# A change to a kernel

A Trainium2 kernel in raw Bass. Each change is traced through the code before it is run; then its result is given, and at the end why.

## The inputs

From the reference program:

~~~python
D_MODEL = 1024
BATCH = 1
SEQ = 512
DEPTH = 1
HEAD_DIM = 64
DIL_GROUPS = ((128, 1), (512, 4), (2048, 16))
DIL_HEADS_PER_GROUP = 4
N_DIL_HEADS = DIL_HEADS_PER_GROUP * len(DIL_GROUPS)
N_SB_HEADS = 8
DIL_WIDTH = N_DIL_HEADS * HEAD_DIM
DIL_OUT_WIDTH = DIL_HEADS_PER_GROUP * HEAD_DIM
SB_WIDTH = N_SB_HEADS * HEAD_DIM
D_FF = 4 * D_MODEL
BLOCK = 128
RMS_EPS = 1e-6
NEG_INF = -1e30
IN_COLS = 3 * DIL_WIDTH + 3 * SB_WIDTH + 2 * D_MODEL
SPLITS = (DIL_WIDTH, 2 * DIL_WIDTH, 3 * DIL_WIDTH,
          3 * DIL_WIDTH + SB_WIDTH, 3 * DIL_WIDTH + 2 * SB_WIDTH, 3 * DIL_WIDTH + 3 * SB_WIDTH,
          3 * DIL_WIDTH + 3 * SB_WIDTH + D_MODEL)
CHUNK = 64
N_META = 16
EPS = 1e-6
POOL_WIDTH = 512
POOL_GROUPS = 4
POOL_GROUP_DIM = POOL_WIDTH // POOL_GROUPS
POOL_WINDOWS = (2, 4, 8, 16)
GLA_HEADS = 4
GLA_DK = 64
GLA_DV = 128
GLA_KEY = GLA_HEADS * GLA_DK
GLA_VAL = GLA_HEADS * GLA_DV
GLA_GATE_RANK = 16
GLA_TAU = 16.0
D_FF_2 = 4 * D_MODEL
def setup_inputs(seed=0):
    out = dict(first_inputs(seed))
    for name, value in second_inputs(seed + 1).items():
        if name != "x":
            out[name + "_2"] = value
    return out
def setup_inputs(seed=0):
    import zlib
    import numpy as np
    out = dict(_drawn_inputs(seed))
    spreads = {}
    factors = {'norm_mix_g': 4.122,
     'b_gate': 8.0,
     'b_gate_2': 3.797,
     'gla_norm_2': 4.107,
     'norm_mlp_g': 4.287}
    for name, (base, spread) in spreads.items():
        noise = np.random.default_rng([zlib.crc32(name.encode()), seed]).standard_normal(out[name].shape)
        drawn = base * np.exp(spread * noise) if base else spread * noise
        out[name] = __import__('jax').numpy.asarray(drawn.astype(out[name].dtype))
    for name, factor in factors.items():
        out[name] = (out[name] * factor).astype(out[name].dtype)
    return out
~~~

## The kernel

This version passes the check below. Parts that the changes do not touch are left out, as marked.

~~~python
from contextlib import ExitStack
import concourse.bass as bass
from concourse import mybir
F32 = mybir.dt.float32
F32R = mybir.dt.float32r
I32 = mybir.dt.int32
BF16 = mybir.dt.bfloat16
U32 = mybir.dt.uint32
ALU = mybir.AluOpType
ACT = mybir.ActivationFunctionType
AX_X = mybir.AxisListType.X
P = 128
DM = 1024
KT = DM // P
S1 = 512
META = 16
S2 = META + S1
ONE, ALL, REAL = 1, 2, 3
# ... lines 19 to 36 left out
G_MLP, G_FIN, G_MIX2, G_FFN2, G_FIN2, B_GATE, B_GATE2, POOL_SC, GLA_G, G_MIX, NVEC = (
# ... lines 38 to 47 left out
N_MIX, N_MERGE, N_MLP, N_HID = 0, 8, 16, 24
# ... lines 49 to 127 left out
def build(nc, d):
# ... lines 129 to 134 left out
    def weight_view(name, at, kt, cols):
        if name == "pool_mix":
            return d["w_pool_mix_2"][0].rearrange("g c e -> c g e")
        if name in ("mlp_out", "mlp_out_2"):
            c, i = at
            w = d["w_mlp_out" if name == "mlp_out" else "w_ff2_2"][0]
            return w[c * DM:(c + 1) * DM, i * 256:(i + 1) * 256].rearrange("(k p) n -> p k n", p=P)
        w = d[{"w_in": "w_in", "w_up_dil": "w_up_dil", "w_up_sb": "w_up_sb", "w_out": "w_out",
               "mlp_in": "w_mlp_in", "w_in_2": "w_in_2", "pool_out": "w_pool_out_2",
               "gla_out": "w_gla_out_2", "w_out_2": "w_out_2", "mlp_in_2": "w_ff1_2"}[name]][0]
        return w[:, at:at + cols].rearrange("(k p) n -> p k n", p=P)
    ctx = ExitStack()
    with ctx:
        def sb(name, shape, dt=F32):
            return ctx.enter_context(nc.sbuf_tensor(name, shape, dt))
        def sem(name):
            return ctx.enter_context(nc.semaphore(name))
        X = sb("X", [P, KT, S2])
        Ah, Al = sb("Ah", [P, KT, S2], F32R), sb("Al", [P, KT, S2], F32R)
        Bh, Bl = sb("Bh", [P, KT, S2], F32R), sb("Bl", [P, KT, S2], F32R)
        raw = sb("raw", [P, 2, 2 * DM])
        wh, wl = sb("wh", [P, 2, DM], F32R), sb("wl", [P, 2, DM], F32R)
# ... lines 157 to 161 left out
        vecT = sb("vecT", [P, NVEC])
# ... lines 163 to 170 left out
        ps = ctx.enter_context(nc.psum_tensor("ps", [P, 8, 512], F32))
# ... lines 172 to 194 left out
        Vs = [SQ[:, :, :].rearrange("p a b -> p (a b)")[:, 0:DM].rearrange("p (c x) -> p c x", c=4),
              F[:, :, :].rearrange("p a b -> p (a b)")[:, 0:DM].rearrange("p (c x) -> p c x", c=4)]
# ... lines 197 to 219 left out
        apad = region(12160, 2, S2)
        G2 = region(14208, 2, S1)
        reset = region(14208, PADL)
        UU = region(15232, 2, S2)
        E2 = lr = region(16288, S2)
        v2 = region(16816, 4, PADL)
        ma = region(15232, 8, S1)
        SQ2, SS2 = region(8576, 2, S1), region(9600, S2)
        gain2 = region(10128, KT)
        meta2 = region(10136, KT, META)
        msq = region(10264, KT, META)
        wsum = SQ
# ... lines 232 to 245 stand in the diff
        f_ready, hi_split, act_ready = sem("f_ready"), sem("hi_split"), sem("act_ready")
        sq_ready, ss_done = sem("sq_ready"), sem("ss_done")
        stat_done, ms_ready, sqrt_ready, rstd_ready = (
            sem("stat_done"), sem("ms_ready"), sem("sqrt_ready"), sem("rstd_ready"))
        consts_ready, pool_step = sem("consts_ready"), sem("pool_step")
        di_ready, dist_step = sem("di_ready"), sem("dist_step")
        bias_ready = sem("bias_ready")
        gain_psum, gain_ready, late_scaled = sem("gain_psum"), sem("gain_ready"), sem("late_scaled")
        vec_psum, vec_ready, halfb_ready = sem("vec_psum"), sem("vec_ready"), sem("halfb_ready")
        xt_psum, xt_copied, meta_psum, meta_copied = (
            sem("xt_psum"), sem("xt_copied"), sem("meta_psum"), sem("meta_copied"))
        vtrans_done, vnat_copied = sem("vtrans_done"), sem("vnat_copied")
        gate_done = sem("gate_done")
        scores_done, logits_done, max_done, negmax_ready, probs_ready = (
            sem("scores_done"), sem("logits_done"), sem("max_done"), sem("negmax_ready"), sem("probs_ready"))
        pt_psum, pt_copied, pv_done, rden_done, p_norm = (
            sem("pt_psum"), sem("pt_copied"), sem("pv_done"), sem("rden_done"), sem("p_norm"))
        oa_hi, oa_ready, vs_landed = sem("oa_hi"), sem("oa_ready"), sem("vs_landed")
        sb_scores, sb_rest, sb_take, sb_scan, sb_probs = (
            sem("sb_scores"), sem("sb_rest"), sem("sb_take"), sem("sb_scan"), sem("sb_probs"))
        restart_ready, futureb_ready = sem("restart_ready"), sem("futureb_ready")
        sb_pt_psum, sb_pt_copied, sb_pv = sem("sb_pt_psum"), sem("sb_pt_copied"), sem("sb_pv")
        ob_hi, ob_ready = sem("ob_hi"), sem("ob_ready")
        gain2_ready, meta_sum, meta_hi, meta_split = (
            sem("gain2_ready"), sem("meta_sum"), sem("meta_hi"), sem("meta_split"))
        sq2_ready, ss2_done, sqrt1_ready, ms1_step = (
            sem("sq2_ready"), sem("ss2_done"), sem("sqrt1_ready"), sem("ms1_step"))
        x_normed = sem("x_normed")
        zeros2_ready = sem("zeros2_ready")
        gu_psum, u_ready, u_abs, u_exp, u_ln, la_ready, bs_ready, ebe_ready = (
            sem("gu_psum"), sem("u_ready"), sem("u_abs"), sem("u_exp"), sem("u_ln"), sem("la_ready"),
            sem("bs_ready"), sem("ebe_ready"))
        vr_psum, vr_copied = sem("vr_psum"), sem("vr_copied")
        d_ready, d_abs, d_exp, qk_ready, mm_done, sc_done = (
            sem("d_ready"), sem("d_abs"), sem("d_exp"), sem("qk_ready"), sem("mm_done"), sem("sc_done"))
        kn_psum, kn_copied, kv_psum, st_done = sem("kn_psum"), sem("kn_copied"), sem("kv_psum"), sem("st_done")
        o_step, o_sq, o_ms, o_sqrt, o_rstd, o_copied, o_turned = (
            sem("o_step"), sem("o_sq"), sem("o_ms"), sem("o_sqrt"), sem("o_rstd"), sem("o_copied"),
            sem("o_turned"))
        win_done = sem("win_done")
        silu_tanh, silu_done = sem("silu_tanh"), sem("silu_done")
        y_ready, y_psum, y_copied, y_low, y_high, out_done = (
            sem("y_ready"), sem("y_psum"), sem("y_copied"), sem("y_low"), sem("y_high"), sem("out_done"))
        def dense_psum(t, kind):
            if kind == ONE:
                return ps[:, t % 2, :]
            bank = 2 * ((t + 1) % 2)
            if kind == REAL:
                return ps[:, bank, :]
            return ps[:, bank:bank + 2, 0:HALF2]
# ... lines 296 to 304 left out
        def width(kind):
            return S2 if kind == ALL else S1
        def raw_half(p_slot, half, kt, n):
            return raw[:, p_slot, 0:kt * n * P].rearrange("p (k n) -> p k n", k=kt)[
                :, :, half * P:(half + 1) * P]
        def raw_slab(t):
            p, half, kt, n = slab[t]
# ... lines 312 to 321 stand in the diff
            return ap.rearrange("p (n c r) -> p n r c", n=4, c=4)
        def by_class(ap):
            return ap.rearrange("p (c i) -> p i c", c=4)
        def oa_bank(k):
            return 7 - k % 2
# ... lines 327 to 351 left out
        NORMED, HIDDEN = {ONE: (Bh, Bl), REAL: (Ah, Al)}, {ONE: (Ah, Al), REAL: (Bh, Bl)}
        MLPS = {ONE: (T_MLP, N_HID, first_mlp), REAL: (T2_MLP, N2_HID, second_mlp)}
        block = ctx.enter_context(nc.Block())
        @block.sync
        def _(sp):
            def load_x(i):
                at = slice(i * 256, (i + 1) * 256)
                sp.dma_start(xnat[:, :, at], d["x"][0].rearrange("(a p) d -> p a d", p=P)[:, :, at])\
                  .then_inc(x_in[i], 16)
            def params():
                row = 0
                for name, n in (("norm_mlp_g", 8), ("norm_final_g", 8), ("norm_mix_2", 8),
# ... lines 364 to 366 left out
                    sp.dma_start(vrow[row:row + n, :], v.rearrange("(a b) -> a b", b=P)).then_inc(params_in, 16)
                    row += n
                sp.dma_start(mnat[0:META, :], d["meta_tokens_2"]).then_inc(params_in, 16)
                for i in range(2):
                    sp.dma_start(wgu[16 * i:16 * i + 16, :], d["w_gate_up_2"][0]).then_inc(params_in, 16)
            def load(p):
                name, at, kt, n, t = loads[p]
                if p >= 2:
                    sp.wait_ge(lo_ready, loads[p - 2][4] + loads[p - 2][3])
                view = weight_view(name, at, kt, n * P)
                sp.dma_start(raw[:, p % 2, 0:kt * n * P].rearrange("p (k n) -> p k n", k=kt), view)\
                  .then_inc(w_landed[p % 2], 16)
            def mlp_loads(which, w1, w2):
                t0, _, p0 = MLPS[which]
                with sp.Fori(0, CHUNKS - 1) as c:
                    for i in range(8):
                        sp.wait_ge(lo_ready, t0 + 16 * c + 2 * i - 2)
                        if i < 4:
                            src = w1[:, bass.ds(c * DM + i * 256, 256)]
                        else:
                            src = w2[bass.ds(c * DM, DM), (i - 4) * 256:(i - 3) * 256]
# ... lines 388 to 399 stand in the diff
                load(p)
            sp.wait_ge(vnat_copied, 6)
            for n in range(2):
                w = 32 * (n + 1)
                for g in (1, 2):
                    sp.dma_start(Vs[n][(g - 1) * w:g * w, :, :], Vna[0:w, :, g * 256:(g + 1) * 256])\
# ... lines 406 to 408 left out
            mlp_loads(ONE, d["w_mlp_in"][0], d["w_mlp_out"][0])
# ... lines 410 to 414 left out
            for a in range(4):
                sp.wait_ge(y_low, a + 1)
                sp.wait_ge(y_high, a + 1)
                sp.dma_start(d["out"][0, a * P:(a + 1) * P, :], ON[:, a, :]).then_inc(out_done, 16)
            sp.wait_ge(out_done, 64)
        @block.gpsimd
        def _(pool):
            step = 0
            def after(ins):
                nonlocal step
                step += 1
                ins.then_inc(pool_step, 1)
                pool.wait_ge(pool_step, step)
            after(pool.memset(ident[:, :], 0.0))
# ... lines 429 to 438 stand in the diff
                pool.iota(DI0[rows, :], pattern=[[-1, 256]], base=P + c, channel_multiplier=4).then_inc(di_ready, 1)
                pool.wait_ge(di_ready, 2 * c + 1)
                pool.iota(DI4[rows, :], pattern=[[-1, 128]], base=96, channel_multiplier=1).then_inc(di_ready, 1)
                pool.wait_ge(di_ready, 2 * c + 2)
            pool.tensor_copy(identb[:, :], ident[:, :]).then_inc(futureb_ready, 1)
# ... lines 444 to 446 left out
            def add_squares(norm, kind):
                w = width(kind)
                pool.wait_ge(stat_done, norm)
                for m in range(KT - 1):
                    f = 8 * (norm - 1) + m
                    pool.wait_ge(sq_ready, f + 1)
                    if m == 0:
                        pool.tensor_copy(SS[:, 0:w], SQ[:, f % 2, 0:w]).then_inc(ss_done, 1)
# ... lines 455 to 461 stand in the diff
                    v = masks[64 * h:64 * h + 64, i, :].rearrange("p (a b) -> p a b", b=b)
                    after(pool.affine_select(out=v, in_=v, compare_op=ALU.is_ge, fill=0.0, base=0,
                                             pattern=[[-b, CH // b], [0, b]], channel_multiplier=1))
                    after(pool.affine_select(out=v, in_=v, compare_op=ALU.is_ge, fill=0.0, base=b - 1,
# ... lines 466 to 469 left out
            add_squares(1, ONE)
            pool.wait_ge(act_ready, N_MERGE + 8)
# ... lines 472 to 477 left out
            g2 = vecT[:, G_MIX2:G_MIX2 + KT]
            pool.tensor_tensor(gain2, vecT[:, G_FIN:G_FIN + KT], g2, ALU.mult)
            pool.tensor_tensor(meta2, X[:, :, 0:META], g2.unsqueeze(2).to_broadcast([P, KT, META]), ALU.mult)\
                .then_inc(gain2_ready, 1)
            after(pool.tensor_tensor(msq, X[:, :, 0:META], X[:, :, 0:META], ALU.mult))
            after(pool.tensor_tensor(msq[:, 0:4, :], msq[:, 0:4, :], msq[:, 4:8, :], ALU.add))
            after(pool.tensor_tensor(msq[:, 0:2, :], msq[:, 0:2, :], msq[:, 2:4, :], ALU.add))
            pool.tensor_tensor(SS2[:, 0:META], msq[:, 0, :], msq[:, 1, :], ALU.add).then_inc(meta_sum, 1)
            pool.wait_ge(stat_done, 2)
            for m in range(KT - 1):
# ... lines 488 to 495 left out
                if m == 0:
                    pool.tensor_copy(SS2[:, META:S2], SQ2[:, 0, :]).then_inc(ss2_done, 1)
                else:
                    pool.wait_ge(ss2_done, m)
                    pool.tensor_tensor(SS2[:, META:S2], SS2[:, META:S2], SQ2[:, m % 2, :], ALU.add)\
                        .then_inc(ss2_done, 1)
            done = 0
            for g in range(4):
# ... lines 504 to 509 left out
                for k in range(g + 1):
                    s = 2 ** k
                    nxt = wsum[:, k % 2, 0:S2]
                    lo = 2 * s - 1 if k < g else META
                    pool.tensor_tensor(nxt[:, lo:], cur[:, lo:], cur[:, lo - s:S2 - s], ALU.add)\
                        .then_inc(win_done, 1)
                    done += 1
                    pool.wait_ge(win_done, done)
                    cur = nxt
            add_squares(3, REAL)
            add_squares(4, REAL)
# ... lines 521 to 528 stand in the diff
                p, half, kt, n = slab[t]
                if half == 0:
                    act.wait_ge(w_landed[p % 2], 16 * (p // 2 + 1))
                if t >= 2:
                    act.wait_ge(slab_done, t - 1)
                if t == T2_LR:
                    act.activation(lr_slab(0), raw_slab(t)[:, :, 0:16], ACT.Copy).then_inc(hi_ready, 1)
                else:
                    act.activation(w_slab(wh, t % 2, kt), raw_slab(t), ACT.Copy).then_inc(hi_ready, 1)
            def split(n, dst, src):
                act.wait_ge(f_ready, staged(n))
                act.activation(dst, src, ACT.Copy).then_inc(hi_split, 1)
            def square(norm, m, kind):
# ... lines 542 to 544 left out
                src = X[:, m, S2 - width(kind):S2]
                act.activation(SQ[:, f % 2, 0:width(kind)], src, ACT.Square).then_inc(sq_ready, 1)
            def feed(norm, n, m, col, kind, dst=None, ready=None):
                if ready is not None:
                    ready()
                if m == KT - 1:
                    square(norm, m, kind)
                act.activation((Ah if dst is None else dst)[:, m, 0:width(kind)], X[:, m, S2 - width(kind):S2],
                               ACT.Copy, scale=vecT[:, col + m:col + m + 1]).then_inc(hi_split, 1)
                if m < KT - 1:
                    square(norm, m, kind)
# ... lines 556 to 562 left out
            def mlp_chunk(which, c, last):
                t0, n0, p0 = MLPS[which]
                w = width(which)
                for j in range(16):
                    t = t0 + j
                    def weights():
                        if last and j >= 14:
                            convert(t + 16 * c + 2)
                        else:
                            i = (j + 2) // 2
                            if j % 2 == 0:
                                act.wait_ge(w_landed[(p0 + i) % 2], (p0 + i) // 2 * 16 + 16 + 64 * c)
                            act.wait_ge(slab_done, t + 16 * c + 1)
                            act.activation(w_slab(wh, t % 2, KT), raw_half((p0 + i) % 2, j % 2, KT, 2), ACT.Copy)\
                               .then_inc(hi_ready, 1)
                    if j < 7:
                        weights()
                    if j < 8:
                        act.wait_ge(f_ready, staged(n0) + 8 * c + j)
                        act.activation(HIDDEN[which][0][:, j, 0:w], F[:, (n0 + j) % 2, 0:w], ACT.Copy)\
                           .then_inc(hi_split, 1)
                    elif last:
                        m = j - 8
                        act.wait_ge(evac_done, t + 16 * c + 1)
                        square(2 if which == ONE else 4, m, which)
                        if which == ONE:
                            x = X[:, m, META:S2]
# ... lines 590 to 593 left out
                            act.activation(SQ2[:, m % 2, :], x, ACT.Square, scale=vecT[:, G_FIN + m:G_FIN + m + 1])\
                               .then_inc(sq2_ready, 1)
                            act.activation(Bh[:, m, META:S2], x, ACT.Copy, scale=gain2[:, m:m + 1])\
                               .then_inc(hi_split, 1)
                            if m == 0:
                                act.activation(Bh[:, :, 0:META], meta2, ACT.Copy).then_inc(meta_hi, 1)
                        else:
                            act.activation(Y[:, m, :], X[:, m, META:S2], ACT.Copy,
                                           scale=vecT[:, G_FIN2 + m:G_FIN2 + m + 1]).then_inc(y_ready, 1)
                            if m == 4:
                                act.wait_ge(y_psum, 4)
                                for a in range(4):
                                    act.activation(ON[:, a, 0:512], ps[:, Y_BANKS[a], :], ACT.Copy)\
                                       .then_inc(y_copied, 1)
                    if j >= 7:
                        weights()
            def mlp(which):
                with act.Fori(0, CHUNKS - 1) as c:
                    mlp_chunk(which, c, False)
                mlp_chunk(which, CHUNKS - 1, True)
            act.preload_act_table(ACT.Sqrt)
# ... lines 615 to 649 stand in the diff
                act.wait_ge(vtrans_done, i + 1)
                act.activation(dst, ps[:, 6 + i % 2, :].rearrange("p (a b) -> p a b", a=4), ACT.Copy)\
                   .then_inc(vnat_copied, 1)
            for t in range(T_QKV_A + 3, T_GATE_A):
                convert(t + 1)
                if t == T_QKV_A + 9:
                    act.wait_ge(vec_ready, 1)
                    act.activation(halfb[:, :], vecT[:, B_GATE:B_GATE + 16], ACT.Copy, scale=0.5)\
# ... lines 658 to 661 left out
            convert(T_GATE_A + 1)
# ... lines 663 to 673 left out
            def dil_copy(u):
# ... lines 675 to 679 left out
                act.activation(PT[:, :, 0:ncol], ps[:, 4:6, 0:ncol], ACT.Copy).then_inc(pt_copied, 1)
            def dil_scale(u):
# ... lines 682 to 684 left out
                for b in range(2):
                    x = 2 * u + b
                    act.activation(Lg[u % 2][:, b, 0:ncol], Lg[u % 2][:, b, 0:ncol], ACT.Copy,
                                   scale=stat[:, 3, x:x + 1]).then_inc(p_norm, 1)
            def oa_hi_copy(k):
                act.wait_ge(pv_done, 2 * k + 2)
                act.activation(oa_view(Bh, 3 - k), oT_view(k), ACT.Copy).then_inc(oa_hi, 1)
            for u in range(DIL_STEPS):
                if u >= 1:
                    convert(T_GATE_A + u + 1)
# ... lines 695 to 721 left out
            def sb_copy(w):
# ... lines 723 to 726 left out
                act.activation(PTb[:, :, 0:nk], ps[:, 4:6, 0:nk], ACT.Copy).then_inc(sb_pt_copied, 1)
            def ob_hi_copy(k):
                n = 3 - k
                act.wait_ge(sb_pv, 4 * k + 4)
                act.activation(Bh[:, 2:6, n * P:(n + 1) * P],
                               ps[:, ob_bank(n), :].rearrange("p (a b) -> p a b", a=4), ACT.Copy).then_inc(ob_hi, 1)
# ... lines 733 to 751 left out
            for m in range(KT):
                if m >= 1:
                    convert(T_OUT + m + 1)
                feed(1, N_MLP + m, m, G_MLP, ONE, Bh, lambda: act.wait_ge(evac_done, T_OUT + m + 1))
# ... lines 756 to 774 left out
            def job(what):
# ... lines 776 to 778 left out
                elif kind == "v_rows":
# ... lines 780 to 784 left out
                    if h == 3:
                        act.wait_ge(vr_psum, 5)
                        act.activation(Vn[0:CH, 4, :], ps[0:CH, 6, :], ACT.Copy).then_inc(vr_copied, 1)
# ... lines 788 to 802 left out
                elif kind == "unit_mm":
                    y = what[1]
                    if U_END <= y < U_START:
                        j = y - U_END
                        act.wait_ge(kn_psum, j + 1)
                        act.activation(Kn[:, j, :], ps[:, 6 + j, :], ACT.Copy).then_inc(kn_copied, 1)
# ... lines 809 to 830 left out
            def evac(t):
# ... lines 832 to 845 left out
                elif T2_GO <= t < T2_OUT:
                    n = N2_M + t - T2_GO
                    if t == T2_GO:
                        act.wait_ge(slab_done, T2_GO)
# ... lines 850 to 862 left out
            for m in range(KT):
                convert(T2_OUT + m + 1)
                feed(3, N2_FFN + m, m, G_FFN2, REAL, Ah, lambda: act.wait_ge(evac_done, T2_OUT + m + 1))
# ... lines 866 to 876 left out
        def _(dve):
            def convert(t):
                if t >= T_END:
                    return
                kt = slab[t][2]
                dve.wait_ge(hi_ready, t + 1)
                if t == T2_LR:
                    dve.tensor_tensor(lr_slab(16), raw_slab(t)[:, :, 0:16], lr_slab(0), ALU.subtract)\
                       .then_inc(lo_ready, 1)
                else:
                    dve.tensor_tensor(w_slab(wl, t % 2, kt), raw_slab(t), w_slab(wh, t % 2, kt), ALU.subtract)\
                       .then_inc(lo_ready, 1)
            def split(n, lo, src, hi):
                dve.wait_ge(hi_split, n + 1)
                dve.tensor_tensor(lo, src, hi, ALU.subtract).then_inc(act_ready, 1)
# ... lines 892 to 897 left out
            def feed(norm, n, m, col, kind, hi=None, lo=None):
                w = width(kind)
                hi, lo = (Ah, Al) if hi is None else (hi, lo)
                if m == KT - 1 and norm >= 1:
                    add_square(norm, m, kind)
                dve.wait_ge(hi_split, n + 1)
                dve.scalar_tensor_tensor(out=lo[:, m, 0:w], in0=X[:, m, S2 - w:S2], scalar=vecT[:, col + m:col + m + 1],
                                         in1=hi[:, m, 0:w], op0=ALU.mult, op1=ALU.subtract).then_inc(act_ready, 1)
            def stats(norm):
                dve.wait_ge(stat_done, norm + 1)
                dve.tensor_scalar(RS[:, 0:S1], ps[:, 7, :], 1.0 / DM, EPS, ALU.mult, ALU.add).then_inc(ms_ready, 1)
# ... lines 909 to 911 left out
            def scaled(t, dst, kind, rows=P):
                scale = RS[0:rows, META:S2] if kind == REAL else RS[0:rows, 0:width(kind)]
                dve.wait_ge(slab_done, t + 1)
                dve.tensor_tensor(tokens(dst, kind), dense_psum(t, kind)[0:rows], tokens(scale, kind), ALU.mult)\
                   .then_inc(evac_done, 1)
            def gated(t, no, g, dst, kind):
                dve.wait_ge(slab_done, t + 1)
# ... lines 919 to 921 left out
            def add_half(t, m, kind):
                dve.wait_ge(slab_done, t + 1)
# ... lines 924 to 926 left out
            def add_residual(t, ps_t, m, kind):
                dve.wait_ge(slab_done, t + 1)
                dve.tensor_tensor(X[:, m, META:S2], X[:, m, META:S2], dense_psum(ps_t, kind), ALU.add)\
                   .then_inc(evac_done, 1)
            def mlp_chunk(which, c, last):
                t0, n0, p0 = MLPS[which]
                w = width(which)
                for j in range(16):
                    t = t0 + j
                    def weights():
                        if last and j >= 14:
                            convert(t + 16 * c + 2)
                        else:
                            dve.wait_ge(hi_ready, t + 16 * c + 3)
                            dve.tensor_tensor(w_slab(wl, t % 2, KT), raw_half((p0 + (j + 2) // 2) % 2, j % 2, KT, 2),
                                              w_slab(wh, t % 2, KT), ALU.subtract).then_inc(lo_ready, 1)
                    if j < 7:
                        weights()
                    if j < 8:
                        f = F[:, (n0 + j) % 2, 0:w]
                        dve.wait_ge(slab_done, t + 16 * c + 1)
                        dve.tensor_tensor(f, dense_psum(t, which), RS[:, 0:w], ALU.mult).then_inc(evac_done, 1)
# ... lines 949 to 951 left out
                        dve.wait_ge(hi_split, n0 + 8 * c + (j + 1))
                        dve.tensor_tensor(HIDDEN[which][1][:, j, 0:w], f, HIDDEN[which][0][:, j, 0:w], ALU.subtract)\
                           .then_inc(act_ready, 1)
                    else:
                        add_residual(t + 16 * c, t, j - 8, which)
                        if last:
                            m = j - 8
                            if m == KT - 1:
                                add_square(2 if which == ONE else 4, m, which)
                            if which == ONE:
                                if m == KT - 1:
# ... lines 963 to 965 left out
                                    dve.tensor_tensor(SS2[:, META:S2], SS2[:, META:S2], SQ2[:, m % 2, :], ALU.add)\
                                       .then_inc(ss2_done, 1)
                                dve.wait_ge(hi_split, N2_MIX + m + 1)
                                dve.scalar_tensor_tensor(out=Bl[:, m, META:S2], in0=X[:, m, META:S2],
                                                         scalar=gain2[:, m:m + 1], in1=Bh[:, m, META:S2],
                                                         op0=ALU.mult, op1=ALU.subtract).then_inc(act_ready, 1)
                                if m == 0:
                                    dve.wait_ge(meta_hi, 1)
                                    dve.tensor_tensor(Bl[:, :, 0:META], meta2, Bh[:, :, 0:META], ALU.subtract)\
# ... lines 975 to 981 left out
            def vectors_and_distances():
# ... lines 983 to 1004 left out
                dve.tensor_copy(vecT[:, 0:G_MIX], ps[:, 5, 0:G_MIX]).then_inc(vec_ready, 1)
                dve.wait_ge(meta_psum, 1)
                dve.tensor_copy(X[:, :, 0:META], ps[:, 4, 0:KT * META].rearrange("p (a b) -> p a b", a=KT))\
                   .then_inc(meta_copied, 1)
                dve.wait_ge(vec_ready, 1)
            dve.wait_ge(gain_psum, 1)
            dve.tensor_copy(vecT[:, G_MIX:G_MIX + KT], ps[:, 5, 0:KT]).then_inc(gain_ready, 1)
# ... lines 1012 to 1037 stand in the diff
                    dve.wait_ge(vtrans_done, i - 13)
                dst = qa[:, i, :] if i < 6 else ka[:, i - 6, :] if i < 12 else vt[:, i % 2, :]
                if i < 6:
                    return by_block(dst), src.rearrange("p (n r c) -> p n r c", n=4, c=4)
                if i in (6, 7, 12, 13):
                    return dst, src
                return by_class(dst), src.rearrange("p (i c) -> p i c", c=4)
            for t in (0, 1):
                dve.wait_ge(slab_done, t + 1)
                dve.tensor_copy(*qkv_a(t, dense_psum(t, ONE))).then_inc(evac_done, 1)
                convert(t + 2)
            dve.wait_ge(x_summed, 4)
            dve.tensor_scalar(r_x, stat[:, 4, 4:8], 1.0 / DM, EPS, ALU.mult, ALU.add).then_inc(ms_ready, 1)
# ... lines 1051 to 1062 left out
            for t in range(T_QKV_A + 3, T_GATE_A + 1):
                dve.wait_ge(slab_done, t)
                dst, src = qkv_a(t - 1, dense_psum(t - 1, ONE))
                dve.tensor_tensor(dst, src, qkv_a(t - 1, RS[:, 0:S1])[1], ALU.mult).then_inc(evac_done, 1)
                if t < T_GATE_A:
                    convert(t + 1)
# ... lines 1069 to 1135 left out
            def ob_lo(k):
                n = 3 - k
                dve.wait_ge(ob_hi, k + 1)
                dve.tensor_tensor(Bl[:, 2:6, n * P:(n + 1) * P],
                                  ps[:, ob_bank(n), :].rearrange("p (a b) -> p a b", a=4),
                                  Bh[:, 2:6, n * P:(n + 1) * P], ALU.subtract).then_inc(ob_ready, 1)
# ... lines 1142 to 1157 left out
            for m in range(KT):
# ... lines 1159 to 1161 left out
                if m >= 2:
                    dve.wait_ge(act_ready, n - 1)
# ... lines 1164 to 1178 left out
            def first_stats():
                dve.wait_ge(stat_done, 3)
                dve.tensor_scalar(RS1, ps[:, 7, :], 1.0 / DM, EPS, ALU.mult, ALU.add).then_inc(ms1_step, 1)
                dve.wait_ge(ms1_step, 1)
                dve.tensor_scalar(RS[:, META:S2], RS1, EPS, None, ALU.mult).then_inc(ms1_step, 1)
# ... lines 1184 to 1206 left out
            def evac(t):
# ... lines 1208 to 1211 left out
                elif t < T2_A:
                    dve.wait_ge(slab_done, t + 1)
                    dve.scalar_tensor_tensor(out=q2[:, t - T2_Q, :], in0=dense_psum(t, REAL), scalar=0.125,
                                             in1=RS[:, META:S2], op0=ALU.mult, op1=ALU.mult).then_inc(evac_done, 1)
# ... lines 1216 to 1222 left out
                elif t == T2_PM:
                    dve.wait_ge(slab_done, t + 1)
                    for g in range(4):
                        n = N2_PM + g
                        dve.wait_ge(act_ready, n - 1)
# ... lines 1228 to 1251 left out
                elif t < T2_OUT:
# ... lines 1253 to 1257 left out
                    if m >= 2:
                        dve.wait_ge(act_ready, n - 1)
                    dve.tensor_tensor(f, ma[:, m, :], g, ALU.add).then_inc(f_ready, 1)
            def job(what):
                kind = what[0]
                if kind == "gate_up":
                    for j in range(2):
                        dve.wait_ge(gu_psum, j + 1)
                        dve.tensor_scalar(tokens(UU[:, j, :], 2), ps[:, 4 + 2 * j:6 + 2 * j, 0:HALF2],
                                          vecT[:, B_GATE2 + j:B_GATE2 + j + 1], None, ALU.add).then_inc(u_ready, 1)
                elif kind == "decay":
                    for j in range(2):
                        dve.wait_ge(u_ln, j + 1)
                        dve.scalar_tensor_tensor(out=la[:, j, PAD:PADL], in0=UU[:, j, :], scalar=0.0, in1=E2,
                                                 op0=ALU.min, op1=ALU.subtract).then_inc(la_ready, 1)
# ... lines 1273 to 1413 left out
            dve.tensor_scalar(r_tok, ps[:, 7, 0:4], 1.0 / DM, EPS, ALU.mult, ALU.add).then_inc(ms_ready, 1)
# ... lines 1415 to 1422 left out
        def _(pe):
            def products(t_ps, slot, kt, Oh, Ol, o0, kind, k_from, k_to, ready=None, col0=0):
                h, l = w_slab(wh, slot, kt), w_slab(wl, slot, kt)
                last = None
                for k in range(k_from, k_to):
                    if ready is not None:
                        ready(k)
                    for i, (a, b) in enumerate(((h, Oh), (h, Ol), (l, Oh))):
                        start, stop = k == 0 and i == 0, k == kt - 1 and i == 2
                        if kind == ALL:
                            for half in range(2):
                                last = pe.matmul(dense_psum(t_ps, ALL)[:, half, :], a[:, k, :],
                                                 b[:, o0 + k, half * HALF2:(half + 1) * HALF2],
                                                 start=start, stop=stop)
                        else:
                            last = pe.matmul(dense_psum(t_ps, kind), a[:, k, :], b[:, o0 + k, col0:col0 + S1],
                                             start=start, stop=stop)
                return last
            def slab_start(t):
                pe.wait_ge(lo_ready, t + 1)
                if t >= 2:
                    pe.wait_ge(evac_done, t - 1)
            def full_slab(t, Oh, Ol, o0, kind, ready=None, col0=0):
                kt = slab[t][2]
                slab_start(t)
                products(t, t % 2, kt, Oh, Ol, o0, kind, 0, kt, ready, col0).then_inc(slab_done, 1)
            def split_ready(n0):
                return lambda k: pe.wait_ge(act_ready, n0 + k + 1)
# ... lines 1451 to 1456 left out
            def slab_with_stats(t, ops, kind, ready, sums):
                slab_start(t)
                products(t, t % 2, KT, *ops, 0, kind, 0, KT // 2, ready)
                sums()
                products(t, t % 2, KT, *ops, 0, kind, KT // 2, KT, ready).then_inc(slab_done, 1)
            def mlp_chunk(which, c, last):
                t0, n0, _ = MLPS[which]
                for j in range(1, 16 if last else 17):
                    t = t0 + j
                    pe.wait_ge(lo_ready, t + 16 * c + 1)
                    pe.wait_ge(evac_done, t + 16 * c - 1)
                    ready = None
                    if j == 8:
                        def ready(k):
                            pe.wait_ge(act_ready, n0 + 8 * c + (k + 1))
                    ops = HIDDEN[which] if 8 <= j < 16 else NORMED[which]
                    products(t, t % 2, KT, *ops, 0, which, 0, KT, ready).then_inc(slab_done, 1)
                    if last and which == REAL and j >= 9:
# ... lines 1475 to 1483 left out
            def mlp(which):
                norm, feed_n = (1, N_MLP) if which == ONE else (3, N2_FFN)
                slab_with_stats(MLPS[which][0], NORMED[which], which, split_ready(feed_n),
                                lambda: stats(norm))
                with pe.Fori(0, CHUNKS - 1) as c:
                    mlp_chunk(which, c, False)
# ... lines 1490 to 1502 stand in the diff
                pe.wait_ge(params_in, 16 * 12)
                pe.wait_ge(gain_ready, 1)
                pe.transpose(ps[:, 5, 0:G_MIX], vrow[0:G_MIX, :], ident[0:G_MIX, 0:G_MIX]).then_inc(vec_psum, 1)
                for m in range(KT):
                    mm = pe.transpose(ps[:, 4, m * META:(m + 1) * META], mnat[0:META, m * P:(m + 1) * P],
                                      ident[0:META, 0:META])
                mm.then_inc(meta_psum, 1)
            def warm(n):
# ... lines 1511 to 1546 stand in the diff
                for a in range(4):
                    mm = pe.transpose(ps[:, 6 + i % 2, a * P:(a + 1) * P], src[:, a * P:(a + 1) * P], ident[:, :])
                mm.then_inc(vtrans_done, 1)
            for t in range(2, T_GATE_A):
                full_slab(t, Ah, Al, 0, ONE)
                if t == 2:
                    pe.wait_ge(xt_copied, len(X_ON_DVE))
                    pe.wait_ge(xt_copied_act, len(X_ON_ACT))
# ... lines 1555 to 1686 left out
            for i in range(SB_STEPS):
                if i < 16:
# ... lines 1689 to 1692 left out
                    if i % 2:
                        mm.then_inc(slab_done, 1)
# ... lines 1695 to 1715 left out
            def first_stats():
# ... lines 1717 to 1720 left out
                pe.matmul(ps[:, 5, 0:META], ones[:, :], SS2[:, 0:META], start=True, stop=True).then_inc(stat_done, 1)
# ... lines 1722 to 1824 left out
            for t in range(T2, T2_OUT):
                if t == T2_PM:
# ... lines 1827 to 1829 left out
                    for g in range(4):
                        pe.wait_ge(act_ready, N2_POOL + g + 1)
                        for i, (a, b) in enumerate(((h, Ah), (h, Al), (l, Ah))):
                            mm = pe.matmul(pool_bank(g), a[:, g, :], b[:, g, 0:S1], start=(i == 0), stop=(i == 2))
                    mm.then_inc(slab_done, 1)
# ... lines 1835 to 1838 left out
                elif t == T2_LR:
# ... lines 1840 to 1846 left out
                    mm.then_inc(slab_done, 1)
# ... lines 1848 to 1880 left out
~~~

## The check

Each version is built for the chip and then run in the instruction-level simulator with its race detector on. The run must end, and the outputs must be finite and agree with the reference within bounds. A version can fail by a data race, a semaphore race, a deadlock, NaN or inf, wrong values, a read of memory that it has not written, or a refusal by the build. The simulator fills memory that was never written with NaN and refuses most reads of bytes that still belong to an earlier tile.

## Change 1, to the kernel above

~~~diff
--- before.py
+++ after.py
@@ -232,14 +232,16 @@
         Y = region(0, 8, S1)
         ON = region(4096, 4, DM)
         Y_BANKS = (1, 3, 4, 5)
-        X_BANKS = (2, 3, 4, 6, 7)
-        X_ON_ACT, X_ON_DVE = (1, 2, 4, 5, 7), (0, 3, 6)
+        X_BANKS = (2, 3, 4, 6, 7, 5)
+        X_ON_ACT, X_ON_DVE = (2, 3, 4, 5, 7), (0, 1, 6)
         r_tok = stat[:, 4, 0:4]
         r_x = stat[:, 4, 8:12]
         params_in, gain_in = sem("params_in"), sem("gain_in")
         x_in = [sem(f"x_in{i}") for i in range(4)]
         w_landed = [sem("w_landed0"), sem("w_landed1")]
-        w_first, xt_copied_act = sem("w_first"), sem("xt_copied_act")
+        w_first = [sem(f"w_first{i}") for i in range(3)] + [w_landed[0]]
+        w_first_hi, w_first_lo = sem("w_first_hi"), sem("w_first_lo")
+        xt_copied_act = sem("xt_copied_act")
         x_summed, x_diag = sem("x_summed"), sem("x_diag")
         hi_ready, lo_ready = sem("hi_ready"), sem("lo_ready")
         slab_done, evac_done = sem("slab_done"), sem("evac_done")
@@ -312,10 +314,10 @@
             return raw_half(p % 2, half, kt, n)
         def lr_slab(col):
             return w_slab(wh, T2_LR % 2, KT)[:, :, col:col + 16]
-        def first_raw(part):
-            return raw[:, 0, part * DM:(part + 1) * DM].rearrange("p (k t n) -> p t k n", k=4, t=2)
-        def first_weights(w, part):
-            return w[:, :, part * 512:(part + 1) * 512].rearrange("p t (k n) -> p t k n", k=4)
+        def first_raw(q):
+            return raw[:, 0, q * S1:(q + 1) * S1].rearrange("p (k t n) -> p t k n", k=2, t=2)
+        def first_weights(w, q):
+            return w[:, :, q * 256:(q + 1) * 256].rearrange("p t (k n) -> p t k n", k=2)
         def w_slab(w, slot, kt):
             return w[:, slot, 0:kt * P].rearrange("p (k n) -> p k n", k=kt)
         def by_block(ap):
@@ -388,12 +390,10 @@
                         sp.dma_start(raw[:, (p0 + i) % 2, :].rearrange("p (k n) -> p k n", k=KT),
                                      src.rearrange("(k p) n -> p k n", p=P))\
                           .then_inc(w_landed[(p0 + i) % 2], 16)
-            load_x(0)
-            load_x(1)
-            load_x(2)
-            sp.dma_start(raw[:, 0, DM:2 * DM].rearrange("p (k n) -> p k n", k=4),
-                         weight_view("w_in", 0, KT, 2 * P)[:, 4:KT, :]).then_inc(w_landed[0], 16)
-            load_x(3)
+            for q in range(4):
+                load_x(q)
+                sp.dma_start(raw[:, 0, q * S1:(q + 1) * S1].rearrange("p (k n) -> p k n", k=2),
+                             weight_view("w_in", 0, KT, 2 * P)[:, 2 * q:2 * q + 2, :]).then_inc(w_first[q], 16)
             load(1)
             params()
             for p in range(2, T_GATE_A // 2 + 3):
@@ -429,10 +429,13 @@
             pool.memset(ones[:, :], 1.0).then_inc(consts_ready, 1)
             pool.affine_select(out=ident[:, :], in_=ident[:, :], compare_op=ALU.not_equal, fill=1.0, base=0,
                                pattern=[[-1, P]], channel_multiplier=1).then_inc(consts_ready, 1)
-            def convert_first(part):
-                pool.wait_ge(w_landed[0] if part else w_first, 16)
-                pool.tensor_copy(first_weights(wh, part), first_raw(part)).then_inc(hi_ready, 1)
-            convert_first(0)
+            def convert_first(q, done):
+                pool.wait_ge(w_first[q], 16)
+                pool.tensor_copy(first_weights(wh, q), first_raw(q)).then_inc(done, 1)
+            convert_first(0, w_first_hi)
+            convert_first(1, hi_ready)
+            convert_first(2, w_first_hi)
+            convert_first(3, hi_ready)
             pool.wait_ge(consts_ready, 2)
             for c in range(4):
                 rows = slice(32 * c, 32 * c + 32)
@@ -455,7 +458,6 @@
                     else:
                         pool.wait_ge(ss_done, f)
                         pool.tensor_tensor(SS[:, 0:w], SS[:, 0:w], SQ[:, f % 2, 0:w], ALU.add).then_inc(ss_done, 1)
-            convert_first(1)
             after(pool.memset(masks[:, :, :], 1.0))
             for i, b in enumerate((32, 16, 8, 4, 2, 1)):
                 for h in range(2):
@@ -521,8 +523,6 @@
         @block.scalar
         def _(act):
             act.dma_start(grow[0:KT, :], d["norm_mix_g"][0].rearrange("(a b) -> a b", b=P)).then_inc(gain_in, 16)
-            act.dma_start(raw[:, 0, 0:DM].rearrange("p (k n) -> p k n", k=4),
-                          weight_view("w_in", 0, KT, 2 * P)[:, 0:4, :]).then_inc(w_first, 16)
             def convert(t):
                 if t >= T_END:
                     return
@@ -615,35 +615,33 @@
             act.wait_ge(gain_ready, 1)
             def x_copy(m):
                 act.wait_ge(xt_psum, m + 1)
-                act.activation(X[:, m, META:S2], ps[:, X_BANKS[m % 5], :], ACT.Copy).then_inc(xt_copied_act, 1)
+                act.activation(X[:, m, META:S2], ps[:, X_BANKS[m % 6], :], ACT.Copy).then_inc(xt_copied_act, 1)
             def x_hi(m):
-                if m in X_ON_ACT:
-                    act.wait_ge(xt_copied_act, X_ON_ACT.index(m) + 1)
-                else:
-                    act.wait_ge(xt_copied, X_ON_DVE.index(m) + 1)
-                act.activation(Ah[:, m, 0:S1], X[:, m, META:S2], ACT.Copy,
+                act.wait_ge(xt_psum, m + 1)
+                act.activation(Ah[:, m, 0:S1], ps[:, X_BANKS[m % 6], :], ACT.Copy,
                                scale=vecT[:, G_MIX + m:G_MIX + m + 1]).then_inc(hi_split, 1)
-            x_copy(1)
             x_hi(0)
             x_hi(1)
-            x_copy(2)
             x_hi(2)
             x_hi(3)
+            x_copy(2)
+            x_copy(3)
+            x_hi(4)
+            x_hi(5)
             x_copy(4)
-            x_hi(4)
             x_copy(5)
-            x_hi(5)
             x_hi(6)
+            x_hi(7)
             x_copy(7)
-            x_hi(7)
             for a in range(4):
-                if a == 2:
+                if a == 1:
                     convert(2)
+                if a == 3:
+                    convert(3)
                 if a >= 1:
                     act.wait_ge(x_summed, a)
                 act.activation(SQ[:, :, :].rearrange("p a b -> p (a b)")[:, 0:DM], xnat[:, a, :], ACT.Square,
                                accum_out=stat[:, 4, 4 + a:5 + a]).then_inc(x_summed, 1)
-            convert(3)
             act.wait_ge(ms_ready, 1)
             act.activation(r_x, r_x, ACT.Sqrt).then_inc(sqrt_ready, 1)
             def v_copy(i, dst):
@@ -1012,26 +1010,31 @@
             dve.wait_ge(gain_ready, 1)
             def x_copy(m):
                 dve.wait_ge(xt_psum, m + 1)
-                dve.tensor_copy(X[:, m, META:S2], ps[:, X_BANKS[m % 5], :]).then_inc(xt_copied, 1)
+                dve.tensor_copy(X[:, m, META:S2], ps[:, X_BANKS[m % 6], :]).then_inc(xt_copied, 1)
             def x_lo(m):
-                feed(0, N_MIX + m, m, G_MIX, ONE)
-            def convert_first(part):
-                dve.wait_ge(hi_ready, part + 1)
-                dve.tensor_tensor(first_weights(wl, part), first_raw(part), first_weights(wh, part), ALU.subtract)\
-                   .then_inc(lo_ready, 1)
+                dve.wait_ge(hi_split, N_MIX + m + 1)
+                dve.scalar_tensor_tensor(out=Al[:, m, 0:S1], in0=ps[:, X_BANKS[m % 6], :],
+                                         scalar=vecT[:, G_MIX + m:G_MIX + m + 1], in1=Ah[:, m, 0:S1],
+                                         op0=ALU.mult, op1=ALU.subtract).then_inc(act_ready, 1)
+            def convert_first(q, landed, n, done):
+                dve.wait_ge(landed, n)
+                dve.tensor_tensor(first_weights(wl, q), first_raw(q), first_weights(wh, q), ALU.subtract)\
+                   .then_inc(done, 1)
             x_copy(0)
             x_lo(0)
-            convert_first(0)
+            convert_first(0, w_first_hi, 1, w_first_lo)
             x_lo(1)
-            x_copy(3)
+            convert_first(1, hi_ready, 1, lo_ready)
             x_lo(2)
             x_lo(3)
-            convert_first(1)
+            x_copy(1)
+            convert_first(2, w_first_hi, 2, w_first_lo)
             x_lo(4)
-            x_copy(6)
             x_lo(5)
+            convert_first(3, hi_ready, 2, lo_ready)
             x_lo(6)
             x_lo(7)
+            x_copy(6)
             def qkv_a(t, src):
                 i = t - T_QKV_A
                 if i >= 14:
@@ -1490,13 +1493,13 @@
                 mlp_chunk(which, CHUNKS - 1, True)
             def turn_x(m):
                 pe.wait_ge(x_in[m // 2], 16)
-                if m >= 5:
-                    if m - 5 in X_ON_ACT:
-                        pe.wait_ge(xt_copied_act, X_ON_ACT.index(m - 5) + 1)
-                    else:
-                        pe.wait_ge(xt_copied, X_ON_DVE.index(m - 5) + 1)
+                if m == 5:
+                    pe.wait_ge(gain_ready, 1)
+                if m >= 6:
+                    pe.wait_ge(xt_copied, X_ON_DVE.index(m - 6) + 1)
+                    pe.wait_ge(act_ready, N_MIX + m - 6 + 1)
                 for a in range(4):
-                    mm = pe.transpose(ps[:, X_BANKS[m % 5], a * P:(a + 1) * P],
+                    mm = pe.transpose(ps[:, X_BANKS[m % 6], a * P:(a + 1) * P],
                                       xnat[:, a, m * P:(m + 1) * P], ident[:, :])
                 mm.then_inc(xt_psum, 1)
             def turn_vectors():
@@ -1511,36 +1514,60 @@
                 for _ in range(n):
                     pe.matmul(ps[:, 1, 0:P], ident[:, :], ident[:, :], start=True, stop=True)
             pe.wait_ge(consts_ready, 2)
-            warm(8)
+            warm(6)
             pe.wait_ge(gain_in, 16)
             pe.transpose(ps[:, 5, 0:KT], grow[0:KT, :], ident[0:KT, 0:KT]).then_inc(gain_psum, 1)
-            def first_slabs(t, k):
-                pe.wait_ge(lo_ready, 1 + k // 4)
-                mm = products(t, t, KT, Ah, Al, 0, ONE, k, k + 1, split_ready(N_MIX))
-                if k == KT - 1:
-                    mm.then_inc(slab_done, 1)
+            def first_product(t, k, w, x, first=False, last=False):
+                return pe.matmul(dense_psum(t, ONE), w_slab(w, t, KT)[:, k, :], x[:, k, 0:S1], start=first, stop=last)
+            def first_hh(k):
+                if k % 4 < 2:
+                    pe.wait_ge(w_first_hi, 1 + k // 4)
+                else:
+                    pe.wait_ge(hi_ready, 1 + k // 4)
+                pe.wait_ge(hi_split, N_MIX + k + 1)
+                for t in range(2):
+                    first_product(t, k, wh, Ah, first=(k == 0))
+            def first_lh(k):
+                pe.wait_ge(act_ready, N_MIX + k + 1)
+                for t in range(2):
+                    first_product(t, k, wh, Al)
+            def first_hl(k):
+                if k % 4 < 2:
+                    pe.wait_ge(w_first_lo, 1 + k // 4)
+                else:
+                    pe.wait_ge(lo_ready, 1 + k // 4)
+                for t in range(2):
+                    first_product(t, k, wl, Ah)
             turn_x(0)
             turn_x(1)
-            warm(6)
+            warm(4)
+            first_hh(0)
+            first_hh(1)
+            first_lh(0)
             turn_x(2)
             turn_x(3)
-            first_slabs(0, 0)
-            first_slabs(1, 0)
+            first_lh(1)
+            first_hl(0)
+            first_hl(1)
+            first_hh(2)
             turn_x(4)
-            first_slabs(0, 1)
             turn_x(5)
-            first_slabs(1, 1)
-            first_slabs(0, 2)
+            first_hh(3)
+            for k in (2, 3):
+                first_lh(k)
+                first_hl(k)
             turn_x(6)
-            first_slabs(0, 3)
             turn_x(7)
-            first_slabs(1, 2)
-            first_slabs(0, 4)
-            first_slabs(1, 3)
-            for k in range(5, KT):
-                first_slabs(0, k)
-            for k in range(4, KT):
-                first_slabs(1, k)
+            pe.wait_ge(w_first_lo, 2)
+            for t in range(2):
+                for k in range(4, KT):
+                    if k == 6:
+                        pe.wait_ge(lo_ready, 2)
+                    pe.wait_ge(act_ready, N_MIX + k + 1)
+                    first_product(t, k, wh, Ah)
+                    first_product(t, k, wh, Al)
+                    mm = first_product(t, k, wl, Ah, last=(k == KT - 1))
+                mm.then_inc(slab_done, 1)
             def v_turn(i, src):
                 if i >= 2:
                     pe.wait_ge(vnat_copied, i - 1)
~~~

### Trace

1. Inventory, in diff order.
   - Constants: `X_BANKS` gains bank 5 as sixth entry. `X_ON_ACT` becomes (2,3,4,5,7) and `X_ON_DVE` (0,1,6). `w_first` becomes three semaphores plus `w_landed[0]`; `w_first_hi` and `w_first_lo` are new.
   - `first_raw`/`first_weights`: quarters instead of halves.
   - SP: `load_x(q)` alternates with weight quarter q, incrementing `w_first[q]`.
   - Pool: four `convert_first` calls up front; the late one is removed.
   - ACT: its weight DMA is removed, `x_hi` reads PSUM, copies are reordered, `convert(2)` moves to `a == 1` in the square loop, and `convert(3)` moves inside that loop.
   - DVE: `x_lo` reads PSUM; four `convert_first` calls and moved copies.
   - PE: new `turn_x` waits, 6 and 4 warm matmuls, and `first_hh`, `first_lh`, `first_hl` in place of `first_slabs`.

2. Do the quarter views agree? The DMA fills `raw[:, 0, q*512:(q+1)*512]` as 2 k by 256 columns from k rows 2q and 2q+1. `first_raw(q)` reads 512 = 2 k × 2 t × 128. `first_weights` writes columns q*256 to q*256+256 of both slots, which `w_slab` reads as k = 2q, 2q+1. Quarter 3 covers 1536 to 2048, the end of the slot. All four views agree.

3. Counts on weight semaphores. Quarters 0 to 2 have one DMA per semaphore, so 16 means landed. Quarter 3 puts 16 on `w_landed[0]`. `load(2)` adds the next 16 there only after `lo_ready` reaches `loads[0][4] + loads[0][3]` = 0 + 2, and the ACT convert of p=2 waits for 32. Pool gives `hi_ready` 1 (q1) and 2 (q3), DVE gives `lo_ready` the same, and totals stay 2. Could `convert(2)` on ACT raise `hi_ready` before Pool's second increment? It first waits `slab_done` 1, which needs PE past `lo_ready` 2, which needs DVE past `hi_ready` 2. The increments are ordered.

4. Does `load(2)` overwrite raw slot 0 while a quarter is still read? DVE converts q0, q1, q2, q3 in order, and the q3 increment is the one giving `lo_ready` 2. DVE is a strict FIFO. Every DVE convert also waited on its Pool conversion, so Pool's reads are behind it too.

5. PE waits against quarters. `first_hh(0)`, `(1)`: `w_first_hi` 1. `(2)`, `(3)`: `hi_ready` 1. `first_hl(0)`, `(1)`: `w_first_lo` 1, and `(2)`, `(3)`: `lo_ready` 1. For k=4,5 the line `pe.wait_ge(w_first_lo, 2)` covers wl and, through DVE's own wait on `w_first_hi` 2, wh. For k=6,7 `lo_ready` 2 covers both. Ah and Al come by `hi_split` k+1 and `act_ready` k+1, and each x_lo waited its x_hi.

6. Is any product missing or doubled? k=0: hh, lh, hl. k=1: hh, lh, hl. k=2 and 3: hh, then the loop's lh and hl. k=4 to 7: all three inside the t loop. That is 24 per bank. Start is only on hh(0), and last only on the final wl·Ah of k=7. Warm matmuls use bank 1 earlier on the same in-order engine, and slab 1 clears that bank with its start. Transposes go to banks 2 to 7, so the has_written bits of banks 0 and 1 survive.

7. Reuse of transpose banks. `turn_x(6)` writes bank 2, read for m=0 by ACT x_hi(0), DVE x_copy(0) and x_lo(0). It waits `xt_copied` 1 and `act_ready` 1; x_lo(0) waited `hi_split` 1, so all three are done. `turn_x(7)` writes bank 3: `X_ON_DVE.index(1)+1` = 2 and `act_ready` 2, again all three. `turn_x(5)` writes bank 5, where the gain transpose sat. Its only printed reader is the DVE copy raising `gain_ready`, which `if m == 5` waits on.

8. Later users of banks 4 and 5. `turn_vectors` writes both; its call site is left out. After slab 2 PE waits `xt_copied` 3 and `xt_copied_act` 5, matching three and five list entries, and slabs 0 and 1 waited `act_ready` 8. So every hi, lo and copy reader is past. `v_turn` on banks 6 and 7 stands before the slab loop as a definition; its calls are not all printed.

9. Deadlock walk. PE turns 0 and 1, then hh(0), hh(1) need x_hi(0), x_hi(1): `xt_psum` 2 is there. lh(0) needs DVE x_copy(0), x_lo(0). Turns 2, 3; lh(1) needs DVE past convert 0. hl(0), hl(1) pass. hh(2) needs `xt_psum` 3. Turns 4, 5 follow; hh(3) needs x_hi(3), and lh(2), lh(3) need DVE through x_lo(3), with convert 1 before. `turn_x(7)` needs x_copy(1), directly after x_lo(3). ACT x_hi(5) needs `xt_psum` 6, present; x_hi(6), x_hi(7) follow the last turns. No cycle appears.

10. Tail. ACT `convert(2)` at a=1 waits `slab_done` 1 and `convert(3)` at a=3 waits 2, and neither slab depends on the squares. DVE reaches `convert(3)` before `x_summed` 4. The chain ends at `ms_ready` with no cycle.

11. Operands. `scalar_tensor_tensor` has one PSUM tensor input (in0), in1 in SBUF and a [P,1] scalar, which is legal. ACT and DVE read PSUM at fp32. Column `vecT` G_MIX is written before `gain_ready`, awaited on both. X is no longer read by x_hi or x_lo, so its ACT-written parts meet later engines through the `xt_copied_act` wait on PE and subsequent `slab_done`.

12. Can two engines be in one bank together? ACT `x_hi(0)` and DVE `x_copy(0)` both wait only `xt_psum` 1 and read bank 2. ACT `x_copy(2)` and DVE `x_lo(2)` may likewise overlap on bank 4. The Trainium skill's PSUM page says such read/read pairs raise PSUM_COLLISION on silicon. This suspicion stays open for hardware. No bytes change between the reads, so an ordinary data-race test has no conflicting write; whether the simulator also flags two reads cannot be read from the code.

13. Weighing. Write/read pairs, counts and progress all close. The riskiest new access is `turn_x(6)`/`turn_x(7)` overwriting banks 2 and 3, closed by `pe.wait_ge(act_ready, N_MIX + m - 6 + 1)` with the `xt_copied` wait. The remaining risk is the unordered read/read sharing of step 12, which would count as B if the check treats it as a bank conflict. A pass is the likelier forecast.

Verdict before the run: it passes the check (chance of passing: 66 in 100).

### Result

The version failed with a data race.

~~~text
PsumBankConflict: PSUM bank conflict (core 0): Activation READ(ps) and the earlier DVE READ(ps) both use PSUM bank 2, partitions 0-31, and nothing orders them: the earlier instruction is DVE instruction #2 and engine Activation is only synchronized with DVE instructions through #1.
Prior Instruction I-1988 : DVE TensorCopy wait:S[xt_psum]>=1 out=[dt.float32@X_set+16:[[4224, 128], [1, 512]]] in=[dt.float32@ps_set+1024:[[4096, 128], [1, 512]]]  update:S[xt_copied]++1
Current Instruction I-629 : ACT Activation wait:S[xt_psum]>=1 out=[dt.float32r@Ah_set:[[4224, 128], [1, 512]]] in=[dt.float32@ps_set+1024:[[4096, 128], [1, 512]], 0, dt.float32@vecT_set+66:[[74, 128], [1, 1]], 0] func=ActivationFunctionType.Copy  update:S[hi_split]++1
~~~

## Trying a fix

Step 12 found this: I-1988 is DVE `x_copy(0)`, I-629 is ACT `x_hi(0)`, both on bank 2 after only `xt_psum` 1. Its second pair, ACT `x_copy` against DVE `x_lo`, has the same gap for m = 2, 3, 4, 5, 7. Each pair needs one order.

~~~diff
--- before.py
+++ after.py
@@ -616,4 +616,5 @@
             def x_copy(m):
                 act.wait_ge(xt_psum, m + 1)
+                act.wait_ge(act_ready, N_MIX + m + 1)
                 act.activation(X[:, m, META:S2], ps[:, X_BANKS[m % 6], :], ACT.Copy).then_inc(xt_copied_act, 1)
             def x_hi(m):
@@ -1021,6 +1022,6 @@
                 dve.tensor_tensor(first_weights(wl, q), first_raw(q), first_weights(wh, q), ALU.subtract)\
                    .then_inc(done, 1)
+            x_lo(0)
             x_copy(0)
-            x_lo(0)
             convert_first(0, w_first_hi, 1, w_first_lo)
             x_lo(1)
~~~

`x_lo(0)` waits `hi_split` 1, so `x_copy(0)` behind it follows `x_hi(0)`; DVE copies 1 and 6 already follow later `x_lo` calls. ACT copies now follow `x_lo(m)` through `act_ready`. The new risk is a cycle, but each awaited `x_lo(m)` needs only an `x_hi(m)` issued earlier on ACT and Pool's conversions. Counts stay the same. A hidden fault in left-out users of banks 4 to 7 remains possible; a pass is likely. Chance of passing: 85 in 100.

The patched version passed the check.

The run confirms that the patched order passes; no chip run was made. It cures the fault. The swap and the new `act_ready` wait were not tested apart. ACT gives up overlap: `x_hi(4)` now stands behind `x_lo(3)`. Issuing ACT's `x_copy(m)` before `x_hi(m)` would also order the second pairs by the printed waits; that was not run.

## Why change 1 failed

Two engines may not use one PSUM bank and partition quadrant unordered, even when both only read; the Trainium skill's PSUM page gives this rule, and on a chip colliding ScalarE and VectorE reads mostly return wrong data (not run). Before the change `x_hi` and `x_lo` read `X` in SBUF, so one engine alone read each transposed block from its bank, and PE's waits guarded the bank's reuse.

The trace in hindsight. Step 12 had the exact pair and the rule, but left open whether the simulator flags two reads, since "an ordinary data-race test has no conflicting write". The rule it cited needs no write, and the check applies it. The two `wait_ge(xt_psum, m + 1)` lines already showed the pair unordered.

Step 13 kept this sharing as the remaining risk, yet named `turn_x(6)`/`turn_x(7)` as the riskiest new access and held a pass likelier. That reuse is guarded by the waits it quotes; the sharing between ACT and DVE was the new danger.

Step 12's second pair, on bank 4, was also unordered by the printed waits, though not reported. The patched version orders it through `act_ready` 3.

To carry over. When a change makes a second engine use a PSUM bank, list every pair of engines on one partition quadrant of that bank, reads included, and require an order between them; two waits on the same producer semaphore order neither reader after the other.
